# A change to a kernel

A Trainium2 kernel in raw Bass. Each change is traced through the code before it is run; then its result is given, and at the end why.

## The inputs

From the reference program:

~~~python
D_MODEL = 1024
BATCH = 1
SEQ = 2048
DEPTH = 1
DEC_BATCH = 1
DEC_SEQ = 64
PAST_LEN = 512
CHUNK = 64
EPS = 1e-6
NEG_INF = -1e30
A_HEADS = 8
A_KV_HEADS = 2
A_HEAD_DIM = 64
A_GROUP = A_HEADS // A_KV_HEADS
A_WIDTH = A_HEADS * A_HEAD_DIM
A_KV_WIDTH = A_KV_HEADS * A_HEAD_DIM
WINDOW = 128
WIN_CHUNKS = WINDOW // CHUNK
ROPE_DIM = A_HEAD_DIM // 4
ROPE_THETA = 500000.0
ATTN_SCALE = A_HEAD_DIM ** -0.5
B_HEADS = 4
B_KEY_DIM = 128
B_VAL_DIM = 128
B_KEY_WIDTH = B_HEADS * B_KEY_DIM
B_WIDTH = B_HEADS * B_VAL_DIM
COL_SIZES = (A_WIDTH, A_KV_WIDTH, A_KV_WIDTH, A_WIDTH,
             B_KEY_WIDTH, B_KEY_WIDTH, B_WIDTH, B_WIDTH,
             D_MODEL, D_MODEL)
W_IN_COLS = (A_WIDTH + 2 * A_KV_WIDTH + A_WIDTH + 2 * B_KEY_WIDTH
             + 2 * B_WIDTH + 2 * D_MODEL)
kernel_name = 'hybrid_swa_sink_hgrn2_gated_merge_stream_step'
_drawn_inputs = setup_inputs
def setup_inputs(seed: int = 0) -> dict:
    key = jax.random.key(seed)
    ks = jax.random.split(key, 16)
    f32 = jnp.float32
    nrm = jax.random.normal
    return {
        'x_prompt': nrm(ks[0], (BATCH, SEQ, D_MODEL), f32),
        'x_sample': nrm(ks[1], (DEC_BATCH, DEC_SEQ, D_MODEL), f32),
        'cache_attn_k': nrm(ks[2], (DEPTH, DEC_BATCH, WINDOW, A_KV_HEADS, A_HEAD_DIM), f32),
        'cache_attn_v': nrm(ks[3], (DEPTH, DEC_BATCH, WINDOW, A_KV_HEADS, A_HEAD_DIM), f32),
        'state_hgrn': 0.5 * nrm(ks[4], (DEPTH, DEC_BATCH, B_HEADS, B_KEY_DIM, B_VAL_DIM), f32),
        'norm_gain': 1.0 + 0.01 * nrm(ks[5], (DEPTH, D_MODEL), f32),
        'w_in': nrm(ks[6], (DEPTH, D_MODEL, W_IN_COLS), f32) * D_MODEL ** -0.5,
        'attn_sinks': 0.5 * nrm(ks[7], (DEPTH, A_HEADS), f32),
        'hgrn_lb_logits': 0.1 * nrm(ks[8], (DEPTH + 1, B_KEY_WIDTH), f32),
        'hgrn_norm_gain': 1.0 + 0.01 * nrm(ks[9], (DEPTH, B_WIDTH), f32),
        'w_branch_a': nrm(ks[10], (DEPTH, A_WIDTH, D_MODEL), f32) * A_WIDTH ** -0.5,
        'w_branch_b': nrm(ks[11], (DEPTH, B_WIDTH, D_MODEL), f32) * B_WIDTH ** -0.5,
        'w_out': nrm(ks[12], (DEPTH, D_MODEL, D_MODEL), f32) * D_MODEL ** -0.5,
        'final_norm_gain': 1.0 + 0.01 * nrm(ks[13], (D_MODEL,), f32),
    }
def setup_inputs(seed=0):
    import zlib
    import numpy as np
    out = dict(_drawn_inputs(seed))
    spreads = {}
    factors = {'norm_gain': 5.022, 'attn_sinks': 8.0, 'hgrn_norm_gain': 8.0, 'final_norm_gain': 5.483}
    for name, (base, spread) in spreads.items():
        noise = np.random.default_rng([zlib.crc32(name.encode()), seed]).standard_normal(out[name].shape)
        drawn = base * np.exp(spread * noise) if base else spread * noise
        out[name] = __import__('jax').numpy.asarray(drawn.astype(out[name].dtype))
    for name, factor in factors.items():
        out[name] = (out[name] * factor).astype(out[name].dtype)
    return out
~~~

## The kernel

This version passes the check below. Parts that the changes do not touch are left out, as marked.

~~~python
from collections import deque
from contextlib import ExitStack
import concourse.mybir as mybir
F32 = mybir.dt.float32
F32R = mybir.dt.float32r
BF16 = mybir.dt.bfloat16
I32 = mybir.dt.int32
ACT = mybir.ActivationFunctionType
ALU = mybir.AluOpType
AX = mybir.AxisListType
P = 128
D_MODEL = 1024
SEQ, DEC_SEQ = 2048, 64
CHUNK = 64
EPS = 1e-6
NEG_INF = -1e30
WINDOW = 128
HEAD_DIM = 64
A_KV = 2
A_GROUP = 4
ATTN_SCALE = HEAD_DIM ** -0.5
ROPE_DIM = HEAD_DIM // 4
ROPE_THETA = 500000.0
PAST_LEN = 512
B_HEADS = 4
CHUNKS = (SEQ + DEC_SEQ) // CHUNK
GROUPS = 3
NCH = CHUNKS // GROUPS
T = NCH * CHUNK
SUBS = [(0, 5), (5, NCH)]
HALF = max(b - a for a, b in SUBS) * CHUNK
KT = D_MODEL // P
TILES = [(i * P, min(P, T - i * P)) for i in range((T + P - 1) // P)]
NT = len(TILES)
MERGES = D_MODEL // P
START = 16
HT = T // 2
FIRST_PAIRS = 1
GATES = [f"{n}{j}" for n in ("ma", "mb") for j in range(MERGES)]
PLAIN = (["ak", "av", "bf0"] + [f"aq{j}" for j in range(A_GROUP)]
         + [f"{n}{h}" for h in range(B_HEADS) for n in ("bf", "bq", "bi", "bg")][1:]
         + [f"ag{j}" for j in range(A_GROUP)] + GATES[:2 * FIRST_PAIRS])
MIXED = GATES[2 * FIRST_PAIRS:]
BLOCKS = (PLAIN + MIXED + [f"wab{j}" for j in range(MERGES)]
          + [f"wo{j}" for j in range(MERGES)])
NB, NP = len(BLOCKS), len(PLAIN)
BLOCK = {n: b for b, n in enumerate(BLOCKS)}
FIRST = 3
PAIRS = len(MIXED) // 2
OPS = []
for pair in range(PAIRS):
    OPS += [("a11", pair)] + [("s4", pair - 1)] * (pair > 0)
    OPS += [(n, pair) for n in ("a12", "s3", "a22", "s2", "s1")]
OPS.append(("s4", PAIRS - 1))
NO = len(OPS)
OP = {o: n for n, o in enumerate(OPS)}
OP_BANK = {"a11": 0, "a12": 0, "a22": 1, "s3": 2, "s2": 3, "s1": 4, "s4": 4}
AHEAD = 4
FINISH_AFTER = [OP[o] for o in (("a12", 0), ("s3", 0), ("s2", 0), ("a12", 1),
                                ("s4", 1), ("a12", 2), ("a12", 2), ("s3", 2))]
HALVES = 8
NAMES = ([(b, i) for b in range(NP) for i in range(2)] + [(o, 0) for o in OPS]
         + [(b, i) for b in range(NP + len(MIXED), NB) for i in range(2)])
UNITS = len(NAMES)
LOW_FROM = 2 * FIRST
PART = {n: u for u, n in enumerate(NAMES)}
def ring():
    order, held = deque(range(HALVES)), {}
    loads, place, older, nth, raw, below = [0] * HALVES, {}, {}, {}, [], []
    for g in range(GROUPS):
        for name in NAMES:
            if name == (OPS[0], 0):
                raw.append([order.popleft() for _ in range(3)])
                below.append([held[h] for h in raw[g]])
            if name == (BLOCK["wab0"], 0):
                order.extendleft(reversed(raw[g]))
                for i, h in enumerate(raw[g]):
                    held[h] = f"raw_{i + 1}"
            h = order.popleft()
            order.append(h)
            u = g, *name
            place[u], older[u], held[h] = h, held.get(h), u
            if g and not (name[0] in OP) or name[0] not in OP:
                loads[h] += 1
                nth[u] = loads[h]
    return place, older, nth, raw, below
PLACE, OLDER, NTH, RAW, BELOW_RAW = ring()
MADE = {(g, *name) for g in range(GROUPS) for name in NAMES if g == 0 or name[0] in OP}
KEEP = [name for name in NAMES if name[0] not in OP]
KEPT = {}
for n in KEEP:
    KEPT[0, *n] = 1 + sum(PLACE[u] == PLACE[0, *n] for u in KEPT)
def split_no(g, n):
    return n + 1 if g == 0 else UNITS + (g - 1) * NO + n - 2 * NP + 1
X_STEPS = {0: [("x_square", 0, 0)], 1: [("x_square", 1, 0)], 2: [("x_sum", 0, 0)],
           **{3 + q: [("x_split", 0, q)] for q in range(4)},
           7: [("x_sum", 1, 0)], **{8 + q: [("x_split", 1, q)] for q in range(4)}}
X_ALL = ([("x_square", 0, 0), ("x_sum", 0, 0), ("x_square", 1, 0)] + [("x_split", 0, q) for q in range(4)]
         + [("x_sum", 1, 0)] + [("x_split", 1, q) for q in range(4)])
OUT = ([(j, s) for j in range(KT // 2) for s in range(2)] + [(j, s) for s in range(2) for j in range(KT // 2, KT)])
SQUARES = len(OUT) - 2
def lows_after(step):
    kind, a, s = step
    if kind == "evac":
        b = BLOCK[a] + 2
        late = a in ("av", "bf0")
        names = [(b, i) for i in range(2) if (s == 1 if late else i == s)] if FIRST <= b < NP else []
        names += {("ma0", 1): [(OPS[0], 0), (OPS[1], 0)], ("ma1", 1): [(OPS[2], 0), (OPS[3], 0)]}.get((a, s), [])
    elif step == ("t_low", 3, 0):
        names = [(OPS[4], 0)]
    elif kind == "prod":
        names = [(OPS[a + 4], 0)] if 1 <= a < NO - 4 else []
        names += [(BLOCK["wab0"], i) for i in range(2) if a == NO - 2]
    elif kind == "refill":
        names = [(BLOCK["wab1"], i) for i in range(2)]
    elif (kind, s) in (("ya", 1), ("yb", 0)):
        names = [(BLOCK[f"wab{a}"] + 2, int(kind == "yb"))]
    elif kind == "out" and a < MERGES - 2:
        names = [(BLOCK[f"wo{a}"] + 2, i) for i in range(2) if (i == s if a < KT // 2 else s == 0)]
    else:
        names = []
    return [PART[n] for n in names if PART[n] >= LOW_FROM]
def steps(g):
    last, out = g == GROUPS - 1, []
    def block(n):
        return [(kind, n, s) for s in range(2) for kind in ("proj", "evac")]
    hgrn = [["kend_t0", "kend_t1"], ["v_t0", "v_t1"], ["scores_b0", "scores_b1"], ["update0"],
            [], ["read_out0", "read_out1"], [], ["sum_sq0", "sum_sq1"]]
    def recurrence(n, h):
        return [(k[:-1], h, int(k[-1])) for k in hgrn[n]] if h >= 0 else []
    out += [(kind, n, s) for s in range(2) for n in ("ak", "av", "bf0") for kind in ("proj", "evac")]
    if g:
        out[4:4] = [("y_sum", 1, g - 1)]
        out[7:7] = [("y_back", 1, g - 1)]
    for n in ["aq0", "aq1"]:
        out += block(n)
    out += [("v_win", r, 0) for r in range(3)] + [("k_win", 0, 0)]
    for n in ["aq2", "aq3"]:
        out += block(n)
    heads = [(f"{n}{h}", s) for h in range(B_HEADS) for n in ("bf", "bq", "bi", "bg") for s in range(2)]
    for n, half in list(enumerate(heads))[2:]:
        h, i, k = n // 8, n % 8, (n - 2) // 2
        out.append(("proj", *half))
        chunk = [("attend", k - 2, 0)] if n % 2 else [("probs_t", k - 2, 0), ("scores", k, 0)]
        parts = [[t for t in chunk if 0 <= t[1] < NCH], [("evac", *half)], recurrence(i, h - 1)]
        order = {0: (2, 0, 1), 3: (0, 1, 2)}.get(i, (0, 2, 1))
        out += [t for j in order for t in parts[j]]
        if n % 2 == 0:
            out += [(kind, c, 0) for kind, c in (("softmax", k), ("normalise", k - 1)) if 0 <= c < NCH]
        if i == 4:
            out.append(("keys", h, 0))
        if i == 0 and h >= 2:
            out.append(("finish", h - 2, 0))
        if h == B_HEADS - 1:
            out += {6: [("t_mix", 0, 0), ("t_mix", 1, 0)], 7: [("t_mix", 2, 0)]}.get(i, [])
    gates = [(f"ag{j}", s) for j in range(A_GROUP) for s in range(2)]
    for n, half in enumerate(gates):
        parts = [("evac", *half)], recurrence(n, B_HEADS - 1)
        out += [("proj", *half)] + (parts[1] + parts[0] if n == 1 else parts[0] + parts[1])
        if n == 4:
            out.append(("finish", B_HEADS - 2, 0))
        if n >= 5:
            out.append(("t_high", n - 5, 0))
    def prep(*ops):
        return [("prep", n, 0) for n in ops if n < NO]
    firsts = PLAIN[NP - 2 * FIRST_PAIRS:]
    for n, half in enumerate((m, s) for m in firsts for s in range(2)):
        out += [("proj", *half), ("evac", *half)]
        if n == 2 * len(firsts) - 4:
            out += prep(0, 1)
        out += {0: [("t_low", 0, 0)], 1: [("t_low", 1, 0), ("t_low", 2, 0)]}.get(n, [])
        if n == 2 * len(firsts) - 2:
            out += prep(2, 3)
    out += [("t_last", 0, 0), ("prod", 0, 0)] + prep(4) + [("t_low", 3, 0)]
    for n in range(1, NO):
        out += ([("prod", n, 0)] + prep(n + AHEAD))[::1 if OPS[n][0] == "a11" else -1]
        out += [("finish_part", B_HEADS - 1, k) for k, at in enumerate(FINISH_AFTER) if at == n]
        out += {NO - 3: [("fetch", 0, 0)], NO - 1: [("fetch", 1, 0), ("refill", 0, 0)]}.get(n, [])
    for j in range(MERGES):
        out += [(n, j, s) for n in ("ya", "yb") for s in range(2)]
    for n, (j, s) in enumerate(OUT):
        if not last:
            out += X_STEPS.get(n, [])
        out.append(("out", j, s))
        if (j, s) == (KT - 3, 1):
            out += [("y_sum", 0, g), ("y_back", 0, g)]
    if last:
        out += [("y_sum", 1, g), ("y_back", 1, g)]
    out = [t for step in out for t in [step] + [("low", u, 0) for u in lows_after(step) if (g, *NAMES[u]) in MADE]]
    return out
def banks(step):
    kind, a, b = step
    return {"v_win": [7 - a], "k_win": [4], "scores": [3, 4], "probs_t": [5], "attend": [6],
            "kend_t": [7 - b], "v_t": [7 - b], "scores_b": [7 - 2 * b], "update": [3, 4, 5, 6, 7],
            "read_out": [7 - b], "sum_sq": [7 - 2 * b], "x_sum": [6 + a],
            "y_sum": [3 + a]}.get(kind, [])
def plan(g, count):
    count, use, proj = list(count), {}, 2 * g
    place = {}
    for s in steps(g):
        if s[0] in ("proj", "ya", "yb", "out"):
            bs, proj = [proj % 3], proj + 1
        elif s[0] == "prod":
            bs = [OP_BANK[OPS[s[1]][0]]]
        else:
            bs = banks(s) if s[0] != "evac" else []
        place[s] = bs
        for b in bs:
            use[s, b] = count[b]
            count[b] += 1
    return use, place, count
PLAN = []
for group in range(GROUPS):
    PLAN.append(plan(group, PLAN[-1][2] if PLAN else [int(b in (6, 7)) for b in range(8)]))
UPDATE_BANKS = {5: [0, 2], 3: [4, 6], 4: [1, 3, 5, 7], 7: [8, 10], 6: [9]}
UPDATE_BANK = {c: b for b, cs in UPDATE_BANKS.items() for c in cs}
def program(nc, x_t, w, cache_k, cache_v, state, norm_gain, sinks, lb_logits, hgrn_gain, final_gain,
            rope_cos, rope_sin, causal, identity, first_mask, keep_state,
            y, win_k, win_v, state_first, state_last):
    ctx = ExitStack()
    base = (nc.sbuf_base + 31) // 32 * 32
    top = [base]
    def sb(name, shape, dt=F32, at=None):
        size = 2 if dt == BF16 else 4
        for n in shape[1:]:
            size *= n
        size = (size + 31) // 32 * 32
        if at is None:
            at = top[0]
            top[0] += size
        return nc.alloc_sbuf_tensor_at(name, shape, dt, offset=at), at, at + size
    def own(name, shape, dt=F32, at=None):
        return sb(name, shape, dt, at)[0]
    x_hi = own("x_hi", [P, KT, T], F32R)
    x_lo, at_x_lo, _ = sb("x_lo", [P, KT, T], F32R)
    x_raw = own("x_raw", [P, KT, T], F32, at_x_lo)
    ga_hi, at_ga_hi, _ = sb("ga_hi", [P, NCH, A_GROUP, CHUNK], F32R)
    gb_hi, at_gb_hi, _ = sb("gb_hi", [P, B_HEADS, T], F32R)
    ga_lo, at_ga_lo, _ = sb("ga_lo", [P, NCH, A_GROUP, CHUNK], F32R)
    gb_lo, at_gb_lo, _ = sb("gb_lo", [P, B_HEADS, T], F32R)
    q_rot = own("q_rot", [P, NCH, A_GROUP, CHUNK], F32, at_ga_hi)
    attn_o = own("attn_o", [P, NCH, A_GROUP, CHUNK], F32, at_ga_lo)
    q_dec = own("q_dec", [P, B_HEADS, T], F32, at_gb_hi)
    gate_b = own("gate_b", [P, B_HEADS, T], F32, at_gb_lo)
    res = own("res", [P, KT, T], F32, at_ga_lo)
    w_unit, w_raw, w_at = [], [], []
    for h in range(HALVES):
        t, at, end = sb(f"w_unit{h}", [P, 2, KT // 2, P], F32R)
        w_unit.append(t)
        w_at.append(at)
        w_raw.append(own(f"w_raw{h}", [P, KT // 2, P], F32, (at + end) // 2))
    raws = [[own(f"raw_{i + 1}_{g}", [P, KT, P], F32, w_at[h]) for i, h in enumerate(RAW[g])] for g in range(len(RAW))]
    parts = nc.dram_tensor("w_parts", (UNITS, P, 2, KT // 2, P), F32).ap()
    ident, ones = own("ident", [P, P]), own("ones", [P, P])
    ones_r = own("ones_r", [P, P], F32R)
    caus = own("caus", [P, P], I32)
    carry_s = own("carry_s", [P, B_HEADS, P])
    carry_k, carry_v = own("carry_k", [P, CHUNK]), own("carry_v", [P, CHUNK])
    s_first = own("s_first", [P, P])
    decay = own("decay", [P, B_HEADS, NCH])
    gain, gain_b = own("gain", [P, KT]), own("gain_b", [P, B_HEADS])
    sink, neg_sink = own("sink", [P, 4]), own("neg_sink", [P, 4])
    lb, one_lb, logit = own("lb", [P, 4]), own("one_lb", [P, 4]), own("logit", [P, 2, 4])
    eps, pad, root = own("eps", [P, 1]), own("pad", [P, 1]), own("root", [P, 1])
    amask, keep = own("amask", [P, 1]), own("keep", [P, 1], I32)
    rmax, nmax, sarg = own("rmax", [P, 2, 4]), own("nmax", [P, 2, 4]), own("sarg", [P, 2, 4])
    psum_, esink, rden = own("psum_", [P, 2, 4]), own("esink", [P, 2, 4]), own("rden", [P, 2, 4])
    fgain = own("fgain", [P, KT])
    region = top[0]
    kend_tok = own("kend_tok", [P, NT, P])
    rev, inv, keyb, vb = own("rev", [P, T]), own("inv", [P, T]), own("keyb", [P, T]), own("vb", [P, T])
    v_tok, sc_t = own("v_tok", [P, NT, P]), own("sc_t", [P, NT, P])
    st = own("st", [P, NCH, P])
    f, at_f, _ = sb("f", [P, T + 1])
    prod = own("prod", [P, T])
    sq, at_sq, _ = sb("sq", [P, T])
    sq_lo = own("sq_lo", [P, T], F32R, at_sq)
    sq_hi, rs, ob = own("sq_hi", [P, T], F32R), own("rs", [P, T]), own("ob", [P, T])
    t_one = own("t_one", [P, 4, HT], F32, at_f)
    merged_bytes = 2 * MERGES * T * 4
    assert top[0] - region <= merged_bytes, (top[0] - region, merged_bytes)
    top[0] = region + merged_bytes
    sig = own("sig", [P, 2, MERGES, T], F32, region)
    m_lo = own("m_lo", [P, MERGES, T], F32R, region)
    m_hi = own("m_hi", [P, MERGES, T], F32R, region + merged_bytes // 2)
    attn_at = top[0]
    k_rot = own("k_rot", [P, T + CHUNK])
    swap = own("swap", [P, T])
    probs = own("probs", [P, 2, 4, P])
    probs_t = own("probs_t", [P, 4, P])
    v_win = own("v_win", [P, NCH, P])
    k_win = own("k_win", [P, 2, P])
    v_t, _, attn_end = sb("v_t", [P, T + CHUNK])
    cos, sin = own("cos", [P, T]), own("sin", [P, T])
    start_f = own("start_f", [P, T])
    end_one = own("end_one", [P, T], BF16)
    tables_end = top[0]
    top[0] = attn_at
    x_acc = own("x_acc", [P, 2, 2, HALF])
    x_sq = own("x_sq", [P, 2, 2, HALF])
    y_sq, y_acc = own("y_sq", [P, 2, HALF]), own("y_acc", [P, T])
    assert top[0] <= attn_end - 4 * (T + CHUNK), (top[0], attn_end)
    top[0] = attn_at
    t_hi, at_t_hi, _ = sb("t_hi", [P, 3, 4, HT], F32R)
    t_lo, at_t_lo, _ = sb("t_lo", [P, 3, 4, HT], F32R)
    t_top = own("t_top", [P, 3, 4, HT], F32, at_t_hi)
    t_sum = own("t_sum", [P, 3, 4, HT], F32, at_t_lo)
    assert top[0] >= tables_end
    u_sum, at_u, _ = sb("u_sum", [P, 2, HT])
    v_sum = own("v_sum", [P, HT])
    raw = own("raw", [P, T], F32, at_u)
    assert top[0] <= nc.sbuf_usable_end, (top[0], nc.sbuf_usable_end)
    pb = [nc.alloc_psum_tensor(f"bank{b}", [P, 512], F32) for b in range(8)]
    full = [nc.alloc_semaphore(f"bank{b}_full") for b in range(8)]
    read = [nc.alloc_semaphore(f"bank{b}_read") for b in range(8)]
    sem = nc.alloc_semaphore
    w_landed = [sem(f"w_landed{h}") for h in range(HALVES)]
    w_kept = [sem(f"w_kept{h}") for h in range(HALVES)]
    w_high, w_split = sem("w_high"), sem("w_split")
    consts_in, consts_made = sem("consts_in"), sem("consts_made")
    lb_max, lb_exp, lb_made = sem("lb_max"), sem("lb_exp"), sem("lb_made")
    rope_in, flags_in = sem("rope_in"), sem("flags_in")
    k_roped, q_roped, raw_free = sem("k_roped"), sem("q_roped"), sem("raw_free")
    windows_out = sem("windows_out")
    carried = sem("carried")
    row_max, probs_exp, probs_norm = sem("row_max"), sem("probs_exp"), sem("probs_norm")
    f_used, keys_made = sem("f_used"), sem("keys_made")
    sig_made, gates_made = sem("sig_made"), sem("gates_made")
    raw_in = [sem(f"raw_in{q}") for q in range(4)]
    s_made = sem("s_made")
    t_back, t_made, t_high, t_split, t_one_low = (sem("t_back"), sem("t_made"), sem("t_high"), sem("t_split"),
                                                  sem("t_one_low"))
    sq_high, sq_split = sem("sq_high"), sem("sq_split")
    first_made, first_out, last_made, last_out = (sem("first_made"), sem("first_out"),
                                                  sem("last_made"), sem("last_out"))
    ob_copied, finished, gated_a = sem("ob_copied"), sem("finished"), sem("gated_a")
    merged = sem("merged")
    x_landed = [[sem(f"x_landed{s}{q}") for q in range(4)] for s in range(2)]
    x_squared, x_added, x_summed = [[sem(f"{n}{s}") for s in range(2)]
                                    for n in ("x_squared", "x_added", "x_summed")]
    first_used = sem("first_used")
    x_gained, x_scaled, x_high, x_split = sem("x_gained"), sem("x_scaled"), sem("x_high"), sem("x_split")
    gain_in, logit_in = sem("gain_in"), sem("logit_in")
    res_in = [sem(f"res_in{q}") for q in range(4)]
    y_squared, y_added, y_scaled, y_made, y_out = (sem("y_squared"), sem("y_added"), sem("y_scaled"),
                                                   sem("y_made"), sem("y_out"))
    dve_step = sem("dve_step")
    def use(g, last, step, b):
        if g is None:
            return 0
        return PLAN[g][0][step, b]
    def wait_full(eng, g, last, step, b):
        eng.wait_ge(full[b], use(g, last, step, b) + 1)
    def wait_read(eng, g, last, step, b):
        eng.wait_ge(read[b], START + use(g, last, step, b) + 1)
    def wait_block_read(eng, g, last, name):
        halves = [("proj", name, s) for s in range(2)]
        if bank_of(g, halves[0]) != bank_of(g, halves[1]):
            wait_read(eng, g, last, halves[0], bank_of(g, halves[0]))
        wait_read(eng, g, last, halves[1], bank_of(g, halves[1]))
    def wait_bank_free(eng, g, last, step, b):
        eng.wait_ge(read[b], START + use(g, last, step, b))
    def bank_of(g, step):
        return PLAN[g][1][step][0]
    def sub(s):
        return SUBS[s][0] * CHUNK, SUBS[s][1] * CHUNK
    def wait_used(eng, u):
        g, name, i = u
        last = g == GROUPS - 1
        if name in OP:
            step = ("prod", OP[name], 0)
        elif BLOCKS[name].startswith("wo"):
            step = ("out", int(BLOCKS[name][2:]), 1)
        elif BLOCKS[name].startswith("wab"):
            step = ("ya" if i == 0 else "yb", int(BLOCKS[name][3:]), 1)
        else:
            step = ("proj", BLOCKS[name], 1)
        wait_full(eng, g, last, step, bank_of(g, step))
    def wait_kept(eng, u):
        if u in KEPT:
            eng.wait_ge(w_kept[PLACE[u]], 16 * KEPT[u])
    def wait_op_done(eng, g, last, n):
        step = ("prod", n, 0)
        wait_full(eng, g, last, step, bank_of(g, step))
    def wait_ring(eng, g, n):
        u = OLDER[g, OPS[n], 0]
        wait_used(eng, u)
        wait_kept(eng, u)
    def high_of(u):
        return w_unit[PLACE[u]][:, 0]
    def low_of(u):
        return w_unit[PLACE[u]][:, 1]
    def op_source(g, n):
        raw_1, raw_2, raw_3 = raws[g]
        return {"a11": raw_1[:, 0:4, :], "a12": raw_1[:, 4:8, :], "a22": raw_2[:, 4:8, :], "s1": raw_3[:, 0:4, :],
                "s4": raw_3[:, 4:8, :]}.get(OPS[n][0], w_raw[PLACE[g, OPS[n], 0]][:])
    def wait_op_split(eng, g, op, p):
        eng.wait_ge(w_split, split_no(g, PART[(op, p), 0]))
    def groups(eng, body):
        for g in range(GROUPS):
            body(g, g == GROUPS - 1)
    def first_square(s, q):
        n = sub(s)[1] - sub(s)[0]
        tile, i = [[(x_sq, 0), (x_sq, 1), (x_acc, 1), (x_acc, 0)], [(x_sq, 0), (x_sq, 1), (x_acc, 1), (x_sq, 0)]][s][q]
        return tile[:, i, :, 0:n]
    def add_squares(eng, s, gn):
        n = sub(s)[1] - sub(s)[0]
        v = x_acc[:, s, :, 0:n]
        for q in range(1, 4):
            eng.wait_ge(x_squared[s], 4 * gn + q + 1)
            eng.tensor_tensor(v, v, x_sq[:, (3 * s + q - 1) % 2, :, 0:n], ALU.add).then_inc(x_added[s], 1)
            eng.wait_ge(x_added[s], 3 * gn + q)
        eng.tensor_tensor(v[:, 0], v[:, 0], v[:, 1], ALU.add).then_inc(x_summed[s], 1)
    block = ctx.enter_context(nc.Block())
    @block.sync
    def _(sp):
        def free(v):
            wait_used(sp, v)
            wait_kept(sp, v)
        def load_unit(g, name, i):
            u = g, name, i
            v, h = OLDER[u], PLACE[u]
            if v in ("raw_1", "raw_2"):
                at = g
                sp.wait_ge(s_made, 4 * PAIRS * (at + 1))
                wait_op_split(sp, at, "a22", PAIRS - 1)
            elif v == "raw_3":
                wait_op_split(sp, g, "s4", PAIRS - 1)
# ... lines 429 to 434 left out
        def load_block(g, b):
            for i in range(2):
                load_unit(g, b, i)
        def load_pair(g, p):
# ... lines 439 to 443 left out
            else:
                sp.wait_ge(s_made, 4 * (PAIRS * g + p))
                wait_op_split(sp, g, "a22", p - 1)
            sp.dma_start(raw_1[:, 0:4, :], w[b, :, 0:4, :]).then_inc(raw_in[0], 16)
            sp.dma_start(raw_1[:, 4:8, :], w[b, :, 4:8, :]).then_inc(raw_in[1], 16)
            sp.dma_start(raw_2[:, 0:4, :], w[b + 1, :, 0:4, :]).then_inc(raw_in[2], 16)
            sp.dma_start(raw_2[:, 4:8, :], w[b + 1, :, 4:8, :]).then_inc(raw_in[3], 16)
        def load_tables(g):
            sp.dma_start(cos[:], rope_cos[g]).then_inc(rope_in, 16)
            sp.dma_start(sin[:], rope_sin[g]).then_inc(rope_in, 16)
        def fetch_x(g, s):
            lo, hi = sub(s)
            for q in range(4):
                k = slice(2 * q, 2 * q + 2)
                sp.dma_start(x_raw[:, k, lo:hi], x_t[g, :, k, lo:hi]).then_inc(x_landed[s][q], 16)
        def store_y(g, s):
            lo, hi = sub(s)
            for q in range(4):
                k = slice(2 * q, 2 * q + 2)
                sp.wait_ge(y_made, 8 * g + 4 * s + q + 1)
                sp.dma_start(y[g, :, k, lo:hi], res[:, k, lo:hi]).then_inc(y_out, 16)
# ... lines 465 to 518 left out
        def low(name, i):
            u = 0, name, i
            pool.wait_ge(w_high, PART[name, i] + 1)
            pool.tensor_tensor(low_of(u), w_raw[PLACE[u]][:], high_of(u).bitcast(F32),
                               ALU.subtract).then_inc(w_split, 1)
        def x_back(dst, k, t):
            v = slice(4 * k, 4 * k + 4), slice(HT * t, HT * t + HT)
            pool.tensor_tensor(dst, x_hi[:, v[0], v[1]].bitcast(F32), x_lo[:, v[0], v[1]].bitcast(F32),
                               ALU.add).then_inc(t_back, 1)
        def body(g, last):
            for name in NAMES:
                if name == (BLOCK["ag0"], 1):
                    wait_read(pool, g, last, ("attend", NCH - 1, 0), 6)
                    pool.wait_ge(windows_out, 16 * 4 * (g + 1))
                    pool.wait_ge(f_used, START + B_HEADS * (g + 1))
                    x_back(t_sum[:, 2], 1, 1)
                    x_back(t_top[:, 0], 0, 1)
                if name == (BLOCK["wo3"], 1) and not last:
                    add_squares(pool, 1, g + 1)
# ... lines 538 to 546 left out
    def _(act):
        kept = [0]
        def keep_to(part):
            while kept[0] < len(KEEP) and PART[KEEP[kept[0]]] <= part:
                n = PART[KEEP[kept[0]]]
                h = PLACE[0, *NAMES[n]]
                act.wait_ge(w_split, n + 1)
                act.dma_start(parts[n], w_unit[h][:].bitcast(F32)).then_inc(w_kept[h], 16)
                kept[0] += 1
        def high(b):
            for i in range(2):
                u = 0, b, i
                act.wait_ge(w_landed[PLACE[u]], 16 * NTH[u])
                act.activation(high_of(u), w_raw[PLACE[u]][:], ACT.Copy).then_inc(w_high, 1)
        def op_high(g, n):
            op, p = OPS[n]
            wait_ring(act, g, n)
            if op in ("a11", "a12", "a22"):
                act.wait_ge(raw_in[{"a11": 0, "a12": 1, "a22": 3}[op]], 16 * (PAIRS * g + p + 1))
            else:
                act.wait_ge(s_made, 4 * (PAIRS * g + p) + (1 if op == "s3" else 4))
            act.activation(high_of((g, OPS[n], 0)), op_source(g, n), ACT.Copy).then_inc(w_high, 1)
            if g == 0:
                keep_to(PART[OPS[n], 0] - 2)
        def prepare_x(step, g, gn, last):
            kind, s, _ = step
            lo, hi = sub(s)
            n = hi - lo
            def times_gain(q):
                act.wait_ge(x_squared[s], 4 * gn + q + 1)
                for kt in (2 * q, 2 * q + 1):
                    v = x_raw[:, kt, lo:hi]
                    ins = act.activation(v, v, ACT.Copy, scale=gain[:, kt:kt + 1])
                ins.then_inc(x_gained, 1)
# ... lines 581 to 624 left out
        def body(g, last):
            def ahead(n):
                b = BLOCK[n] + 2
                if g == 0 and FIRST <= b < NB and (b < NP or BLOCK[n] >= NP):
                    high(b)
                    keep_to(PART[b, 0] - 2)
                elif g == 0 and b >= NB:
                    keep_to(PART[BLOCK[n] + 1, 1] if BLOCK[n] + 1 < NB else UNITS - 1)
            for step in steps(g):
# ... lines 634 to 762 left out
                elif kind == "t_last":
                    done = ("proj", PLAIN[-1], 1)
                    wait_full(act, g, last, done, bank_of(g, done))
                    act.activation(x_hi[:, 0:4, HT:T], t_one[:], ACT.Copy).then_inc(t_high, 1)
                elif kind == "prep":
                    op_high(g, a)
                elif kind == "fetch":
                    if g == 0:
                        high(BLOCK[f"wab{a}"])
                        keep_to(PART[BLOCK[f"wab{a}"], 0] - 2)
                elif kind == "prod":
                    op, p = OPS[a]
                    bank = bank_of(g, step)
                    q = p + FIRST_PAIRS
                    br, j = q // 4, 2 * (q % 4)
                    if op == "a11":
                        wait_full(act, g, last, step, bank)
                        if q == 4:
                            act.wait_ge(finished, START + B_HEADS * (g + 1))
                        act.activation(u_sum[:, p % 2, :], pb[bank][:, 0:HT], ACT.Copy).then_inc(read[bank], 1)
                    elif op == "a12":
                        wait_full(act, g, last, step, bank)
                        act.activation(sig[:, br, j, 0:HT], pb[bank][:, 0:HT], ACT.Sigmoid).then_inc(read[bank], 1)
                    elif op in ("s2", "s1", "s4"):
                        mixed = ("prod", OP["a22", p], 0) if op == "s2" else step
                        wait_read(act, g, last, mixed, bank_of(g, mixed))
                        v = sig[:, br, j, HT:T] if op == "s4" else sig[:, br, j + 1, (HT if op == "s1" else 0):][:, 0:HT]
                        act.activation(v, v, ACT.Sigmoid).then_inc(gates_made, 1)
                elif kind == "ya" and s == 0:
# ... lines 792 to 815 left out
    def _(dve):
        links = [0]
        def link(ins):
            links[0] += 1
            ins.then_inc(dve_step, 1)
            dve.wait_ge(dve_step, links[0])
# ... lines 822 to 836 left out
                def x_low(q):
                    k = slice(2 * q, 2 * q + 2)
                    dve.wait_ge(x_high, 8 * gn + 4 * s + q + 1)
                    dve.tensor_tensor(x_lo[:, k, lo:hi], x_raw[:, k, lo:hi], x_hi[:, k, lo:hi].bitcast(F32),
                                      ALU.subtract).then_inc(x_split, 1)
# ... lines 842 to 878 left out
        def low(g, n):
            name, i = NAMES[n]
            u = g, name, i
            if (g, n) == (0, LOW_FROM):
                dve.wait_ge(w_split, LOW_FROM)
            dve.wait_ge(w_high, split_no(g, n))
            source = op_source(g, OP[name]) if name in OP else w_raw[PLACE[u]][:]
            dve.tensor_tensor(low_of(u), source, high_of(u).bitcast(F32), ALU.subtract).then_inc(w_split, 1)
        def split(hi, lo, val):
            link(dve.tensor_copy(hi, val))
            return dve.tensor_tensor(lo, val, hi.bitcast(F32), ALU.subtract)
        def add_out_squares(g, n):
            lo, hi = sub(OUT[n][1])
            dve.wait_ge(y_squared, len(OUT) * g + n + 1)
            dve.wait_ge(y_added, SQUARES * g + n - 2)
            dve.tensor_tensor(y_acc[:, lo:hi], y_acc[:, lo:hi], y_sq[:, n % 2, 0:hi - lo],
                              ALU.add).then_inc(y_added, 1)
        def rotate(dst, first):
            v = "p (c t) -> p c t"
            link(dve.tensor_tensor(dst, raw[:].rearrange(v, t=CHUNK), cos[:].rearrange(v, t=CHUNK), ALU.mult))
            link(dve.stream_shuffle(swap[:], raw[:], [i ^ (ROPE_DIM // 2) for i in range(32)]))
            dve.tensor_tensor(swap[:], swap[:], sin[:], ALU.mult).then_inc(raw_free, 1)
            dve.wait_ge(raw_free, START + first)
            return dve.tensor_tensor(dst, dst, swap[:].rearrange(v, t=CHUNK), ALU.add)
        def body(g, last):
            dve.sem_clear(dve_step)
            links[0] = 0
            for step in steps(g):
                kind, a, s = step
                if kind == "evac":
# ... lines 909 to 930 left out
                    elif n == "bf" and s == 1:
# ... lines 932 to 937 left out
                        link(dve.memset(f[:, 0:T + 1:CHUNK], 0.0))
                        link(dve.tensor_tensor_scan(prod[:], f[:, 0:T], start_f[:], 0.0, ALU.mult, ALU.add))
                        link(dve.tensor_copy(decay[:, h, :], prod[:, CHUNK - 1:T:CHUNK]))
                    elif n == "bq":
                        h = int(a[2:])
                        wait_full(dve, g, last, step, bank)
                        dve.tensor_tensor(q_dec[:, h, lo:hi], src, prod[:, lo:hi], ALU.mult).then_inc(read[bank], 1)
                    elif n == "bg":
                        h = int(a[2:])
# ... lines 947 to 961 left out
                elif kind == "keys":
# ... lines 963 to 966 left out
                    dve.tensor_tensor_scan(rev[:, ::-1], f[:, T:0:-1], end_one[:, ::-1],
                                           0.0, ALU.mult, ALU.add).then_inc(f_used, 1)
                    link(dve.reciprocal(inv[:], prod[:]))
                    dve.wait_ge(f_used, START + B_HEADS * g + h + 1)
                    link(dve.tensor_tensor(inv[:], inv[:], keyb[:], ALU.mult))
# ... lines 972 to 1080 left out
                    def back(dst, k, t):
                        v = slice(4 * k, 4 * k + 4), slice(HT * t, HT * t + HT)
                        return dve.tensor_tensor(dst, x_hi[:, v[0], v[1]].bitcast(F32),
                                                 x_lo[:, v[0], v[1]].bitcast(F32), ALU.add)
# ... lines 1085 to 1100 left out
                elif kind == "t_low":
                    dve.wait_ge(t_high, 4 * g + a + 1)
                    dve.tensor_tensor(t_lo[:, a], t_sum[:, a], t_hi[:, a].bitcast(F32),
                                      ALU.subtract).then_inc(t_split, 1)
                elif kind == "prep" and OPS[a][0] == "s3":
                    n, at = a, PAIRS * g + OPS[a][1]
                    raw_1, raw_2, _ = raws[g]
                    wait_ring(dve, g, n)
                    dve.wait_ge(raw_in[0], 16 * (at + 1))
                    dve.wait_ge(raw_in[2], 16 * (at + 1))
                    dve.tensor_tensor(w_raw[PLACE[g, OPS[n], 0]][:], raw_1[:, 0:4, :], raw_2[:, 0:4, :],
                                      ALU.subtract).then_inc(s_made, 1)
                elif kind == "prep" and OPS[a][0] == "s2":
                    n, at = a, PAIRS * g + OPS[a][1]
                    raw_1, raw_2, raw_3 = raws[g]
                    s_two = w_raw[PLACE[g, OPS[n], 0]][:]
                    dve.wait_ge(raw_in[3], 16 * (at + 1))
                    dve.tensor_tensor(raw_3[:, 0:4, :], raw_2[:, 0:4, :], raw_2[:, 4:8, :], ALU.add).then_inc(s_made, 1)
# ... lines 1119 to 1123 left out
                    dve.tensor_tensor(raw_3[:, 4:8, :], raw_1[:, 4:8, :], s_two, ALU.subtract).then_inc(s_made, 1)
                elif kind == "prod" and OPS[a][0] in ("s2", "s1", "s4"):
                    op, p = OPS[a]
                    q = p + FIRST_PAIRS
                    br, j = q // 4, 2 * (q % 4)
                    u = u_sum[:, p % 2, :]
                    def take(dst, add, of):
                        at = ("prod", OP[of, p], 0)
                        b = bank_of(g, at)
                        wait_full(dve, g, last, at, b)
                        dve.tensor_tensor(dst, add, pb[b][:, 0:HT], ALU.add).then_inc(read[b], 1)
                        if of in ("s2", "s3"):
                            wait_read(dve, g, last, at, b)
                    if op == "s2":
                        wait_read(dve, g, last, ("prod", OP["a11", p], 0), 0)
                        take(u, u, "s2")
                        take(v_sum[:], u, "s3")
                        take(sig[:, br, j + 1, 0:HT], v_sum[:], "a22")
                    elif op == "s1":
                        take(sig[:, br, j + 1, HT:T], v_sum[:], "s1")
                    else:
                        take(sig[:, br, j, HT:T], u, "s4")
                elif kind == "low":
                    low(g, a)
                elif kind == "refill" and not last:
                    wait_op_done(dve, g, last, NO - 1)
                    dve.memset(start_f[:], 0.0)
                    link(dve.memset(end_one[:], 0.0))
                    link(dve.memset(end_one[:, CHUNK - 1:T:CHUNK], 1.0))
                elif kind == "ya":
# ... lines 1154 to 1157 left out
                    if a % 2 == 0 and s == 0:
                        n = sum(o[0] in ("s2", "s1", "s4") for o in OPS[:OP["s4", 4 + a // 2 - FIRST_PAIRS] + 1])
                        dve.wait_ge(gates_made, 3 * PAIRS * g + n)
                    dve.tensor_tensor(v, v, pb[bank][:, 0:hi - lo], ALU.mult).then_inc(read[bank], 1)
# ... lines 1162 to 1197 left out
    def _(pe):
        def three_pass(out, w_h, w_l, m_h, m_l, first, last_of_bank, **more):
            pe.matmul(out, w_h, m_h, start=first, stop=False, **more)
            pe.matmul(out, w_h, m_l, start=False, stop=False, **more)
            return pe.matmul(out, w_l, m_h, start=False, stop=last_of_bank, **more)
        def x_side(op, k):
            old = {"a11": (0, 0), "a12": (4, 0), "s1": (0, HT), "s4": (4, HT)}
            if op in old:
                k0, t0 = old[op]
                return [t[:, k0 + k, t0:t0 + HT] for t in (x_hi, x_lo)]
            q = {"s3": 0, "a22": 1, "s2": 2}[op]
            return [t[:, q, k, :] for t in (t_hi, t_lo)]
        def wait_unit(u):
            if u in MADE:
                pe.wait_ge(w_split, split_no(u[0], PART[u[1:]]))
            else:
                pe.wait_ge(w_landed[PLACE[u]], 16 * NTH[u])
# ... lines 1215 to 1237 left out
        def body(g, last):
            for step in steps(g):
                kind, a, s = step
                if kind in ("proj", "out"):
# ... lines 1242 to 1256 left out
                    ins.then_inc(full[bank], 1)
                elif kind == "prod":
                    op, p = OPS[a]
                    bank = bank_of(g, step)
                    u = g, OPS[a], 0
                    wait_unit(u)
                    if p == 0 and op in ("s3", "a22", "s2"):
                        pe.wait_ge(t_split, 3 * g + {"s3": 1, "a22": 2, "s2": 3}[op])
                    if p == 0 and op == "s1":
                        pe.wait_ge(t_one_low, g + 1)
                    wait_bank_free(pe, g, last, step, bank)
                    for k in range(4):
                        ins = three_pass(pb[bank][:, 0:HT], high_of(u)[:, k, :], low_of(u)[:, k, :],
                                         *x_side(op, k), k == 0 and op not in ("a12", "s4"), k == 3,
                                         skip_group_check=True)
                    ins.then_inc(full[bank], 1)
# ... lines 1273 to 1411 left out
def rope_tables():
    import numpy as np
    half = ROPE_DIM // 2
    inv = np.power(np.float32(ROPE_THETA), -np.arange(half, dtype=np.float32) * np.float32(2.0 / ROPE_DIM))
    pos = np.concatenate([PAST_LEN + np.arange(DEC_SEQ), np.arange(SEQ)]).astype(np.float32)
    ang = (inv.astype(np.float32)[:, None] * pos[None, :]).astype(np.float32).astype(np.float64)
    cos = np.ones((HEAD_DIM, pos.size), np.float32)
    sin = np.zeros((HEAD_DIM, pos.size), np.float32)
    cos[:half], cos[half:ROPE_DIM] = np.cos(ang), np.cos(ang)
    sin[:half], sin[half:ROPE_DIM] = -np.sin(ang), np.sin(ang)
    return [np.ascontiguousarray(np.tile(t, (A_KV, 1)).reshape(P, GROUPS, T).transpose(1, 0, 2))
            for t in (cos, sin)]
# ... lines 1424 to 1426 left out
    def heads(rows):
        return rows.reshape(A_KV, A_GROUP, HEAD_DIM, -1).transpose(1, 0, 2, 3).reshape(A_GROUP, P, -1)
    def tiled(cols):
        return cols.reshape(KT, P, P).transpose(1, 0, 2)
    cut = np.split(w_in, np.cumsum([512, 128, 128, 512, 512, 512, 512, 512, D_MODEL]), axis=1)
    names = ["aq", "ak", "av", "ag", "bq", "bf", "bi", "bg", "ma", "mb"]
    cut = dict(zip(names, cut))
# ... lines 1434 to 1475 left out
OUTPUTS = {
# ... lines 1477 to 1479 left out
def kernel(**inputs):
# ... lines 1481 to 1485 left out
    args = {n: nc.dram_tensor(f"in_{n}", a.shape, mybir.dt.from_np(a.dtype), kind="ExternalInput").ap()
            for n, a in arrays.items()}
    outs = {n: nc.dram_tensor(f"out_{n}", shape, F32, kind="ExternalOutput").ap() for n, shape in OUTPUTS.items()}
# ... lines 1489 to 1499 left out
~~~

## The check

Each version is built for the chip and then run in the instruction-level simulator with its race detector on. The run must end, and the outputs must be finite and agree with the reference within bounds. A version can fail by a data race, a semaphore race, a deadlock, NaN or inf, wrong values, a read of memory that it has not written, or a refusal by the build. The simulator fills memory that was never written with NaN and refuses most reads of bytes that still belong to an earlier tile.

## Change 1, to the kernel above

~~~diff
--- before.py
+++ after.py
@@ -50,7 +50,7 @@
 OPS = []
 for pair in range(PAIRS):
     OPS += [("a11", pair)] + [("s4", pair - 1)] * (pair > 0)
-    OPS += [(n, pair) for n in ("a12", "s3", "a22", "s2", "s1")]
+    OPS += [(n, pair) for n in (("a12", "s3") if pair else ("s3", "a12")) + ("a22", "s2", "s1")]
 OPS.append(("s4", PAIRS - 1))
 NO = len(OPS)
 OP = {o: n for n, o in enumerate(OPS)}
@@ -173,7 +173,7 @@
             out += prep(2, 3)
     out += [("t_last", 0, 0), ("prod", 0, 0)] + prep(4) + [("t_low", 3, 0)]
     for n in range(1, NO):
-        out += ([("prod", n, 0)] + prep(n + AHEAD))[::1 if OPS[n][0] == "a11" else -1]
+        out += ([("prod", n, 0)] + prep(n + AHEAD))[::1 if OPS[n][0] in ("a11", "s1") else -1]
         out += [("finish_part", B_HEADS - 1, k) for k, at in enumerate(FINISH_AFTER) if at == n]
         out += {NO - 3: [("fetch", 0, 0)], NO - 1: [("fetch", 1, 0), ("refill", 0, 0)]}.get(n, [])
     for j in range(MERGES):
~~~

### Trace

1. Hunk 1 changes `OPS` for pair 0 only: a11, s3, a12, a22, s2, s1, where a12 came before s3. `OP`, `NAMES`, `PLACE`, `OLDER`, `PART` and `FINISH_AFTER` derive from it; banks 0 (a11, a12) and 2 (s3) are touched. Hunk 2 adds "s1" to the test that picks `[::1]`, so around s1 the steps become prod n, then prep n+4, where prep came first. This touches `w_high`, `w_split` and `s_made` on the ACT, DVE and PE streams.

2. Numbers. `MIXED` holds 14 names, so PAIRS = 7 and NO = 49. The new indices are a11_0=0, s3_0=1, a12_0=2, a22_0=3, s2_0=4, s1_0=5, a11_1=6, s4_0=7, a12_1=8, s3_1=9, a22_1=10, s2_1=11, s1_1=12.

3. Does the early s3 break the accumulation in bank 0? a12 has `start=False` and adds onto a11. s3 starts its own group in bank 2, so bank 0 still sees a11 then a12. s3 needs t_split 3g+1, from `("t_low", 0, 0)`, which is emitted during the first gate halves. This holds.

4. Does prep(1), now s3 on the DVE, block? The ring gives OPS[1] the half of ma0 part 0. `wait_ring` then waits for ("proj","ma0",1) and for its keep DMA. PE reaches that projection without needing the DVE's later work. `keep_to(PART[b, 0] - 2)` with b=ma1 already issues that keep while ag3 is handled. ACT's `op_high` for s3 then waits for s_made 1, which the DVE gives from the same prep. No cycle appears here. How `load_pair` waits before its loads is partly left out.

5. Is raw_1 reloaded too early? The printed guard needs s_made 4*(PAIRS*g+p) and the split of a22 p-1. a22 sits at index 3, above both a12 and s3, so the count covers them.

6. `FINISH_AFTER` begins with OP["a12",0]=2 and OP["s3",0]=1. The loop emits part k where `at == n`, so finish part 1 now comes at n=1 and part 0 at n=2, reversed. The bodies of these parts are left out, so whether part 1 uses part 0's result cannot be settled from the printed lines. It stays an open risk.

7. Hunk 2, first trip: n=5 is s1_0. `([("prod", n, 0)] + prep(n + AHEAD))` now yields prod 5, prep 9. The final comprehension puts `lows_after(step)` directly behind each step. For prod, `names = [(OPS[a + 4], 0)] if 1 <= a < NO - 4` gives OPS[9] for a=5. The stream becomes prod 5, low of op 9, prep 9. Before the change it was prep 9, prod 5, low 9.

8. Op 9 is s3_1. Who serves that low? The DVE: `elif kind == "low": low(g, a)`, whose body has `dve.wait_ge(w_high, split_no(g, n))`. In group 0 that is PART+1, exactly the count that includes op 9's own high.

9. Who raises w_high to it? The printed `w_high` increments are ACT's, and `op_high(0, 9)` makes this one. For s3 it first runs `act.wait_ge(s_made, 4 * (PAIRS * g + p) + (1 if op == "s3" else 4))`, here 5. Pair 0 supplies 4 increments: one from s3 and three from s2. The fifth is the DVE's prep 9, `dve.tensor_tensor(w_raw[...], raw_1..., raw_2..., ALU.subtract).then_inc(s_made, 1)`, which stands behind low 9 in the DVE stream.

10. Can anything else meet the wait? ACT goes through preps in order, so no later high can fill the count. The strict DVE stream cannot pass its own wait. DVE waits for w_high, ACT waits for s_made 5, and the DVE would supply that only afterwards: a closed cycle.

11. Does the existing a11 case show the same shape harmlessly? n=6 gives prod 6, low 10, prep 10, and op 10 is a22, whose high is ACT work on loaded raw data with no DVE prep. That is why a11 tolerates prod-first. A middle trip, n=12, gives low 16, which is s3_2, so it has the same cycle. The last s1, in pair 6, sits at n=47, beyond NO-4, and has no low or prep.

12. Weighing: the cycle at n=5 in group 0 is certain on every schedule. The reversed finish parts come slightly earlier in the stream, but their effect is hidden, and bad values would be compared only after a run that ends. The forecast is a hang, with DVE and ACT waiting on each other around op 9.

Verdict before the run: it deadlocks (chance of passing: 2 in 100).

### Result

The version deadlocked.

~~~text
DeadlockException: Deadlock detected!
simulate(): machine quiescent with 33 timeline(s) still parked — deadlock:
  core 0 I-1055: parked on SemWait { wait: SyncWait { sync_type: semaphore, id: 182, ant_name: Some("x_squared1"), wait_mode: sem_ge_imm, wait_value: Some(6), wait_reg: None }, receive_overhead_ns: 35 }
  core 0 I-1785: parked on SemWait { wait: SyncWait { sync_type: semaphore, id: 157, ant_name: Some("s_made"), wait_mode: sem_ge_imm, wait_value: Some(5), wait_reg: None }, receive_overhead_ns: 8 }
  core 0 I-350: parked on SemWait { wait: SyncWait { sync_type: semaphore, id: 157, ant_name: Some("s_made"), wait_mode: sem_ge_imm, wait_value: Some(8), wait_reg: None }, receive_overhead_ns: 0 }
  core 0 I-4539: parked on SemWait { wait: SyncWait { sync_type: semaphore, id: 132, ant_name: Some("w_high"), wait_mode: sem_ge_imm, wait_value: Some(66), wait_reg: None }, receive_overhead_ns: 7 }
  core 0 I-9911: parked on SemWait { wait: SyncWait { sync_type: semaphore, id: 108, ant_name: Some("bank0_read"), wait_mode: sem_ge_imm, wait_value: Some(38), wait_reg: None }, receive_overhead_ns: 29 }
[cut]
~~~

## Trying a fix

Steps 7 to 10 found it: `w_high` 66 is low 9 (56 + 9 + 1), and `s_made` 5 is the ACT's s3_1. That low must follow prep 9. Step 6's reversal is also mended, by swapping the first two `FINISH_AFTER` names.

~~~diff
--- before.py
+++ after.py
@@ -57,5 +57,5 @@
 OP_BANK = {"a11": 0, "a12": 0, "a22": 1, "s3": 2, "s2": 3, "s1": 4, "s4": 4}
 AHEAD = 4
-FINISH_AFTER = [OP[o] for o in (("a12", 0), ("s3", 0), ("s2", 0), ("a12", 1),
+FINISH_AFTER = [OP[o] for o in (("s3", 0), ("a12", 0), ("s2", 0), ("a12", 1),
                                 ("s4", 1), ("a12", 2), ("a12", 2), ("s3", 2))]
 HALVES = 8
@@ -110,6 +110,8 @@
         names = [(OPS[4], 0)]
     elif kind == "prod":
-        names = [(OPS[a + 4], 0)] if 1 <= a < NO - 4 else []
+        names = [(OPS[a + 4], 0)] if 1 <= a < NO - 4 and OPS[a][0] != "s1" else []
         names += [(BLOCK["wab0"], i) for i in range(2) if a == NO - 2]
+    elif kind == "prep":
+        names = [(OPS[a], 0)] if a > AHEAD and OPS[a - AHEAD][0] == "s1" else []
     elif kind == "refill":
         names = [(BLOCK["wab1"], i) for i in range(2)]
~~~

Around each s1 with a successor the stream becomes prod n, prep n+4, low n+4, so the DVE raises `s_made` before it waits on `w_high`. Each low still occurs once and in order, so `w_split` counts hold, and the wab0 lows after prod 47 stay. Finish parts return to trips 1 and 2. The remaining risk is a left-out wait keyed to the old place of s3_0 or a12_0; it seems small. Chance of passing: 87 in 100.

The patched version passed the check.

The pass confirms that each low of s3_1 to s3_6 belongs behind its own prep; the patched version was not run on a chip. The patch cures the fault and keeps both reorderings. The `FINISH_AFTER` swap puts parts 0 and 1 back on trips 1 and 2; the need for it is not proven. The a11 trips still put a low ahead of its prep, safe while that op is a22.

## Why change 1 failed

An in-order stream cannot pass its own wait to reach the increment that the wait depends on, even when the dependence runs through another engine. Formerly `[::-1]` around s1 put the s3 prep ahead of the low hung on the prod. The Trainium skill's "PSUM — Partial Sum Buffer" calls the VectorE and ScalarE queues strict FIFO, so a chip would hang too (not run).

The trace in hindsight. The forecast of a hang was right, and steps 7 to 10 decided it. Recounted, PAIRS 7, NO 49, the op indices, low 16 at n=12 and the last s1 at 47 hold. Step 11 is wrong that the last s1 has no low: it has no prep and no low of an op, but prod 47 is `NO - 2`, so in group 0 the two wab0 lows follow it. They wait on no DVE prep that stands behind them, so the verdict does not change. Step 9's three increments from s2 rest partly on left-out lines: two are printed, and the waits of 4 per pair imply the third. Step 4 left part of `load_pair` open; the patched version's pass shows no fault there. Step 6's doubt does not touch the patched version, which restores the order of the finish parts.

To carry over. When a step list is reordered and follow-up steps are attached to one of the moved steps, write out each engine's resulting stream and check that no wait precedes the same engine's increment that it depends on, including through another engine.
